# A change to a kernel

A Trainium2 kernel in raw Bass for eight cores. Each change is traced through the code before it is run; then its result is given, and at the end why.

## The inputs

From the reference program:

~~~python
D_MODEL = 1024
BATCH = 8
SEQ = 4096
DEPTH = 1
MIX_W = D_MODEL
FOX_W = MIX_W // 2
LRU_W = MIX_W - FOX_W
FOX_HEADS = 8
FOX_HD = FOX_W // FOX_HEADS
LRU_BLOCKS = 8
LRU_BW = LRU_W // LRU_BLOCKS
LRU_C = 8.0
CONV_K = 4
D_FF = 4 * D_MODEL
Q_BLOCK = 128
LN_EPS = 1e-5
DN_ALPHA = (2.0 * DEPTH) ** 0.25
DN_BETA = (8.0 * DEPTH) ** -0.25
Q_OFF = 0
K_OFF = Q_OFF + FOX_W
V_OFF = K_OFF + FOX_W
LX_OFF = V_OFF + FOX_W
LG_OFF = LX_OFF + LRU_W
FG_OFF = LG_OFF + LRU_W
IN_COLS = FG_OFF + FOX_HEADS
def setup_inputs(seed: int = 0) -> dict:
    key = jax.random.key(seed)
    ks = iter(jax.random.split(key, 32))
    f32 = jnp.float32
    def nrm(shape, scale):
        return jax.random.normal(next(ks), shape, f32) * scale
    d_in, d_ff = D_MODEL ** -0.5, D_FF ** -0.5
    x = jax.random.normal(next(ks), (BATCH, SEQ, D_MODEL), f32)
    w_in = nrm((DEPTH, D_MODEL, IN_COLS), d_in)
    w_in = w_in.at[:, :, V_OFF:V_OFF + FOX_W].multiply(DN_BETA)
    a0 = jax.random.uniform(next(ks), (DEPTH, LRU_W), f32, 0.9, 0.999)
    p = a0 ** (1.0 / LRU_C)
    lru_lambda = jnp.log(p) - jnp.log1p(-p)
    return {
        "x": x,
        "ffn1_w_gate": nrm((DEPTH, D_MODEL, D_FF), d_in),
        "ffn1_w_up": nrm((DEPTH, D_MODEL, D_FF), d_in),
        "ffn1_w_down": nrm((DEPTH, D_FF, D_MODEL), d_ff * DN_BETA),
        "ln1_g": 1.0 + nrm((DEPTH, D_MODEL), 0.02),
        "ln1_b": nrm((DEPTH, D_MODEL), 0.02),
        "w_in": w_in,
        "b_forget": 3.0 + nrm((DEPTH, FOX_HEADS), 0.1),
        "conv_w": nrm((DEPTH, CONV_K, LRU_W), CONV_K ** -0.5),
        "conv_b": nrm((DEPTH, LRU_W), 0.02),
        "rg_wa": nrm((DEPTH, LRU_BLOCKS, LRU_BW, LRU_BW), LRU_BW ** -0.5),
        "rg_ba": nrm((DEPTH, LRU_BLOCKS, LRU_BW), 0.02),
        "rg_wx": nrm((DEPTH, LRU_BLOCKS, LRU_BW, LRU_BW), LRU_BW ** -0.5),
        "rg_bx": nrm((DEPTH, LRU_BLOCKS, LRU_BW), 0.02),
        "lru_lambda": lru_lambda,
        "w_out": nrm((DEPTH, MIX_W, D_MODEL), (MIX_W ** -0.5) * DN_BETA),
        "ln2_g": 1.0 + nrm((DEPTH, D_MODEL), 0.02),
        "ln2_b": nrm((DEPTH, D_MODEL), 0.02),
        "ffn2_w_gate": nrm((DEPTH, D_MODEL, D_FF), d_in),
        "ffn2_w_up": nrm((DEPTH, D_MODEL, D_FF), d_in),
        "ffn2_w_down": nrm((DEPTH, D_FF, D_MODEL), d_ff * DN_BETA),
        "ln3_g": 1.0 + nrm((DEPTH, D_MODEL), 0.02),
        "ln3_b": nrm((DEPTH, D_MODEL), 0.02),
    }
~~~

## The kernel

This version passes the check below. Parts that the changes do not touch are left out, as marked.

~~~python
import collections
import math
import numpy as np
from contextlib import ExitStack
import concourse.bass as bass
import concourse.mybir as mybir
from concourse.bass_utils import run_bass_kernel_spmd
F32 = mybir.dt.float32
BF16 = mybir.dt.bfloat16
AF = mybir.ActivationFunctionType
ALU = mybir.AluOpType
D = 1024
S = 4096
DFF = 4096
T = 512
NT = S // T
NCH = S // 128
IN_COLS = 2568
ALPHA = 2.0 ** 0.25
LN_EPS = 1e-5
EPS_P = LN_EPS / (ALPHA * ALPHA)
C_FFN = 0.25 / ALPHA
C_MIX = 1.0 / ALPHA
NSLOT = 6
# ... lines 25 to 31 stand in the diff
    def din(name, shape):
        return nc.dram_tensor(name, list(shape), F32, kind="ExternalInput").ap()
    x_d = din("x", [S, D])
    xT_d = din("xT", [D, S])
    lng_d = [din("ln1_g", [1, D]), din("ln2_g", [1, D]), din("ln3_g", [1, D])]
    lnb_d = [din("ln1_b", [1, D]), din("ln2_b", [1, D]), din("ln3_b", [1, D])]
    wtl_d = din("w_tiles", [110, 128, 2048])
    wfg_d = din("w_fg", [128, 64])
    bf_d = din("b_forget", [1, 8])
    smallp_d = din("smallp", [128, 32])
    wa_d = din("rg_wa", [1, 8, 64, 64])
    wx_d = din("rg_wx", [1, 8, 64, 64])
    out_d = nc.dram_tensor("out", [S, D], F32, kind="ExternalOutput").ap()
    scr = nc.dram_tensor("wscr", [110, 128, 2048], BF16, kind="Internal").ap()
    def sb(name, shape, dt=F32):
        return stack.enter_context(nc.sbuf_tensor(name, list(shape), dt))
    def sem(name):
        return stack.enter_context(nc.semaphore(name))
    kT = sb("kT", [128, 4, S], BF16)
    Vf = sb("Vf", [128, VW], BF16)
    ws = sb("ws", [128, NSLOT, 2048], BF16)
    xres = sb("xres", [128, 2, 4, D])
    xT = sb("xTs", [128, 2, 8, T], BF16)
    hT = sb("hT", [128, 16, T], BF16)
    hT1 = Vf[:, 0:8192].rearrange("p (b n) -> p b n", b=16)
    qT = sb("qT", [128, 4, T], BF16)
    gel = sb("gel", [128, 4, T])
    lxu = sb("lxu", [128, 4 * (T + 3)])
    lx = lxu[:].rearrange("p (c n) -> p c n", c=4)
    lxu16 = lxu[:].bitcast(BF16)
    Pt = lxu16[:, 0:2048].rearrange("p (w e n) -> p w e n", w=2, e=2)
    foxT = lxu16[:, 2048:4096].rearrange("p (c n) -> p c n", c=4)
    wtmp = lxu[:, 0:1024].rearrange("p (w c n) -> p w c n", w=2, c=4)
    lruT = sb("lruT", [128, 4, T], BF16)
    lnp = sb("lnp", [128, 2, D])
    sg = sb("sg", [128, 2, T])
    xb = sg[:].rearrange("p a n -> p (a n)").bitcast(BF16).rearrange("p (w n) -> p w n", w=2)
    Ov = sb("Ov", [128, T])
    rs = sb("rs", [128, T])
    lru_u = Ov
    lru_r = rs
    lru_s = sb("lru_s", [128, T])
    lru_u16 = lru_s[:].bitcast(BF16)[:, 0:T]
    lru_g = sb("lru_g", [128, T])
# ... lines 76 to 81 stand in the diff
    wfg32 = sb("wfg32", [128, 8, 8])
    wfg = sb("wfg", [128, 8, 8], BF16)
    cumT = sb("cumT", [128, NCH, 8])
    biasT = sb("biasT", [128, NCH, 8])
    refbc = sb("refbc", [128, 8])
    smallp = sb("smallp_sb", [128, 32])
    lamc = sb("lamc", [128, 16])
    bfb = sb("bfb", [128, 8])
    fgz = sb("fgz", [128, 4, 8])
    fge = sb("fge", [128, 4, 8])
    fgs = sb("fgs", [128, 4, 8])
    state = sb("state", [128, 4])
    halo = sb("halo", [128, 4, 3])
    stat6 = sb("stat6", [128, 2, 4, 12])
    mv = sb("mv", [128, 2, 4, 2])
    rstd = sb("rstd", [128, 4])
    expo = sb("expo", [128, 1])
    pbig = stack.enter_context(nc.psum_tensor("pbig", [128, 8, 512], F32))
    def bank(b):
        return pbig[:, b, :]
# ... lines 102 to 112 stand in the diff
    s_c0 = sem("s_c0")
    s_const = sem("s_const")
    s_par = sem("s_par")
    s_zero = sem("s_zero")
    s_wcast = sem("s_wcast")
    s_lam = sem("s_lam")
    s_lamc = sem("s_lamc")
    s_stg = [sem("s_stg%d" % k) for k in range(NSTG)]
    s_cast = [sem("s_cast_dve"), sem("s_cast_act"), sem("s_cast_pool")]
    s_scr = [sem("s_scr%d" % k) for k in range(NSLOT)]
    s_ws = [sem("s_ws%d" % k) for k in range(NSLOT)]
    s_x0 = [[sem("s_x0_%d%d" % (p, h)) for h in range(2)] for p in range(2)]
    s_x = [sem("s_x%d" % p) for p in range(2)]
    s_ost = [sem("s_ost%d" % p) for p in range(2)]
    s_lnp = sem("s_lnp")
    s_g = sem("s_g")
    s_u = sem("s_u")
    s_dn = sem("s_dn")
    s_wdone = sem("s_wdone")
    s_wod = sem("s_wod")
# ... lines 133 to 139 left out
    s_y = sem("s_y")
    s_yo = sem("s_yo")
    s_stat = sem("s_stat")
    s_mv = sem("s_mv")
    s_ve2 = sem("s_ve2")
    s_rstd = sem("s_rstd")
    s_t1 = sem("s_t1")
    s_ln = sem("s_ln")
    s_xb = sem("s_xb")
    s_xt = sem("s_xt")
    s_ve = sem("s_ve")
    s_wd = sem("s_wd")
    s_fga = sem("s_fga")
    s_fge = sem("s_fge")
    s_fgl = sem("s_fgl")
    s_cum = sem("s_cum")
    s_bias = sem("s_bias")
    s_s = sem("s_s")
    s_p = sem("s_p")
    s_msk = sem("s_msk")
# ... lines 160 to 165 stand in the diff
    s_hs = sem("s_hs")
    s_cv = sem("s_cv")
    s_u16 = sem("s_u16")
    s_ga = sem("s_ga")
    s_ge = sem("s_ge")
    s_ae = sem("s_ae")
    s_gu = sem("s_gu")
    s_mx = sem("s_mx")
    s_sq = sem("s_sq")
    s_bt = sem("s_bt")
    s_sc = sem("s_sc")
    s_sta = sem("s_sta")
    s_lru = sem("s_lru")
    NPAR = 19 * 16
    def ford(k, i):
        if k == 0:
            return 0 if i == 0 else 2 * i - 1
        return 15 if i == 7 else 2 * i + 2
    def pj_wide(i, w):
        return 22 * i + (6 + w if w < 8 else 7 + w)
# ... lines 186 to 236 left out
    for i in range(NT - 1):
# ... lines 238 to 307 left out
    WG = [w_groups(pt) for pt in range(NT)]
    def wbank(pt, kind, idx):
        return (4 + WG[pt].index((kind, idx))) % 8
    def wait_evac(eng, pt, kind, idx):
        if kind == "t1":
            eng.wait_ge(s_xt, tp(1, pt, idx) + 1)
        elif kind == "t2":
            eng.wait_ge(s_xt, tp(2, pt - 1, idx) + 1)
        elif kind == "v":
            eng.wait_ge(s_ve, 4 * pt + idx + 1)
        elif kind == "fg":
            eng.wait_ge(s_fga, pt + 1)
        elif kind == "cum":
            eng.wait_ge(s_cum, 2 * pt + 2)
        else:
            eng.wait_ge(s_wd, 16 * pt + idx + 1)
    def wait_wfree(eng, pt, b):
        g = WG[pt]
        p = max(q for q in range(len(g)) if (4 + q) % 8 == b)
        wait_evac(eng, pt, *g[p])
    NJ = [4 * i + 4 for i in range(NT)]
    NU = [4 * n for n in NJ]
    U0 = [sum(NU[:i]) for i in range(NT)]
    A_START = [64 if i in (0, 7) else 2 for i in range(NT)]
    A_END = [90 if i == 0 else 184 for i in range(NT)]
    UT = [[A_START[i] + u * (A_END[i] - A_START[i]) // NU[i] for u in range(NU[i])] for i in range(NT)]
    FLUSH = [UT[i][-1] + 1 for i in range(NT)]
    def units_at(i, t):
        return [u for u in range(NU[i]) if UT[i][u] == t]
    def pair_end(i, c):
        u = (c + 1) * NJ[i]
        return UT[i][u] if u < NU[i] else FLUSH[i]
    def lru_t0(ph, i, c):
        return 16 * c if ph == "A" else (56, 72, 152, 168)[c]
    def lru_tile(ph, i):
        if ph == "A":
            return i if i in (0, 7) else None
        return i + 1 if i <= 5 else None
    def ln3_tile(ph, i):
        if ph == "A" and 1 <= i <= 6:
            return i - 1, 1
        if ph == "F" and i == 7:
            return 6, 40
        return None, 0
    def chunk_at(mh, r):
        return (mh + r // 4 if r < 64 else mh + 16 + (r - 64) // 4) if r % 4 == 0 else None
    def cast_ahead(eng, e_no, n, op):
        for m in range(0, LA + 1) if n == 0 else range(n + LA, n + LA + 1):
            if m >= NSEQ or new_of[m] < 0 or new_of[m] % 3 != e_no:
                continue
# ... lines 358 to 364 left out
    def tensor_program(pe):
# ... lines 366 to 368 left out
                pe.wait_ge(s_cast[o % 3], o // 3 + 1)
            else:
                pe.wait_ge(s_ws[m % NSLOT], 16 * ld_cnt[m])
            return m % NSLOT
        def qk(i, u):
            c, j = divmod(u, NJ[i])
            w = U0[i] + u
            if u == 0:
                pe.wait_ge(s_wd, 16 * i + 16)
                pe.wait_ge(s_ge, 8 * i + 8)
            else:
                pe.wait_ge(s_p, 2 * w)
            c0 = max(j - 4 * i, 0) * 128
            for e in range(2):
                p = slice(64 * e, 64 * e + 64)
                pe.matmul(bank(4 + e)[:, c0:T], lhsT=kT[p, c, j * 128:(j + 1) * 128], rhs=qT[p, c, c0:T],
                          start=True, stop=True).then_inc(s_s, 1)
        def pv(i, u):
            c, j = divmod(u, NJ[i])
            w = U0[i] + u
# ... lines 389 to 408 stand in the diff
            if c == 0:
                if i == 0:
                    pe.wait_ge(s_wcast, 3)
                wait_wfree(pe, i, 4)
                wait_wfree(pe, i, 5)
            else:
                pe.wait_ge(s_ge, 2 * g)
            pe.wait_ge(s_u16, g + 1)
            pe.matmul(bank(4), lhsT=wabd[:, c, :], rhs=lru_u16, start=True, stop=True).then_inc(s_ga, 1)
            pe.matmul(bank(5), lhsT=wxbd[:, c, :], rhs=lru_u16, start=True, stop=True).then_inc(s_ga, 1)
        def side(ph, i, t):
            li = lru_tile(ph, i)
            if li is not None:
                for c in range(4):
                    if t == lru_t0(ph, i, c) + 7:
                        lru_gates(li, c)
            if ph == "A":
                for u in units_at(i, t):
                    qk(i, u)
                    if u > 0:
# ... lines 429 to 431 left out
        def ffn(k, i, ph, pi):
# ... lines 433 to 446 left out
            for half in halves(k, i):
                mh = BASE["f", k, i, half]
                for r in range(96):
                    if ph is not None:
                        side(ph, pi, t)
                    if r < 64:
# ... lines 453 to 462 left out
                        for d4 in range(4):
# ... lines 464 to 469 left out
                            ins = pe.matmul(bank(b), lhsT=ws[:, sl, dc * 256 + (fc % 2) * 128:dc * 256 + (fc % 2 + 1) * 128],
                                            rhs=xT[:, par, dc, :], start=dc == 0, stop=dc == 7)
                        if q == 1:
                            ins.then_inc(s_g, 1)
                        elif q == 3:
                            ins.then_inc(s_u, 1)
                    else:
# ... lines 477 to 485 left out
                        for fcl in range(4):
                            fc = 4 * q + fcl
                            ins = pe.matmul(bank(tc), lhsT=hT[:, fc, tc * 128:(tc + 1) * 128],
                                            rhs=ws[:, sl, fcl * 512:(fcl + 1) * 512], start=fc == 0, stop=fc == 15)
                        if q == 3:
                            ins.then_inc(s_dn, 1)
                        elif tc == 3:
                            ins.then_inc(s_wdone, 1)
                    t += 1
        def ffn_both():
            for s_ix in range(32):
# ... lines 497 to 500 left out
                for up in range(2):
                    sl = weight(2 * (fc // 2) + up)
                    for dc in range(8):
                        if s_ix in (0, 2) and up == 0 and dc % 4 == 0:
                            pe.wait_ge(s_x0[tile][dc // 4], 16)
                        ins = pe.matmul(bank(bg + up), lhsT=ws[:, sl, dc * 256 + (fc % 2) * 128:dc * 256 + (fc % 2 + 1) * 128],
                                        rhs=xT[:, tile, dc, :], start=dc == 0, stop=dc == 7)
                    ins.then_inc(s_u if up else s_g, 1)
            for dh in range(2):
                for q in range(4):
                    sl = weight(16 + 4 * dh + q)
                    for tile in range(2):
                        for tc in range(4):
# ... lines 514 to 518 left out
                            for fcl in range(4):
                                fc = 4 * q + fcl
                                ins = pe.matmul(bank(b), lhsT=(hT1 if tile else hT)[:, fc, tc * 128:(tc + 1) * 128],
                                                rhs=ws[:, sl, fcl * 512:(fcl + 1) * 512], start=fc == 0, stop=fc == 15)
                            if q == 3:
                                ins.then_inc(s_dn, 1)
                            elif tile == 1 and tc == 3:
                                ins.then_inc(s_wdone, 1)
        def transposes(st, i, tc, b):
            o = tp(st, i, tc)
            pe.wait_ge(s_const, 1)
            pe.wait_ge(s_xb, o + 1)
            for dc in range(8):
                ins = pe.transpose(out=bank16(b)[:, dc * 128:(dc + 1) * 128], in_=xb[:, o % 2, dc * 128:(dc + 1) * 128],
                                   identity=identb[:])
            ins.then_inc(s_tp, 1)
        def out_proj(i):
            m = BASE["out", i]
            for dh in range(2):
                for cb in range(2):
                    sl = weight(m + 2 * dh + cb)
                    for tc in range(4):
                        b = 4 * (1 - dh) + tc
                        if cb == 0:
                            if dh == 0 and tc == 0:
# ... lines 544 to 551 stand in the diff
                        else:
                            pe.wait_ge(s_fox, 4 * i + 4)
                        for ml in range(4):
                            mc = 4 * (1 - cb) + ml
                            ins = pe.matmul(bank(b), lhsT=mixT(mc)[:, tc * 128:(tc + 1) * 128],
                                            rhs=ws[:, sl, ml * 512:(ml + 1) * 512], start=cb == 0 and ml == 0,
                                            stop=cb == 1 and ml == 3)
                        if cb == 1:
                            ins.then_inc(s_wo, 1)
                    if cb == 0:
                        ins.then_inc(s_wod, 1)
                    if cb == 0 and dh == 1 and i < 7:
                        for tc in range(2):
                            pe.wait_ge(s_yo, 8 * i + tc + 1)
                            transposes(1, i + 1, tc, 4 + tc)
        def projection(pt):
            m = BASE["in", pt]
            par = pt % 2
            for p, (kind, idx) in enumerate(WG[pt]):
                b = (4 + p) % 8
                if pt > 0 and p < 2:
# ... lines 573 to 581 left out
                if kind == "t1":
                    transposes(1, pt, idx, b)
                elif kind == "t2":
                    transposes(2, pt - 1, idx, b)
                elif kind == "v":
                    pe.wait_ge(s_xt, tp(1, pt, idx) + 1)
                    for dc in range(8):
                        sl = weight(m + dc // 4)
                        ins = pe.matmul(bank(b), lhsT=xT[:, par, dc, idx * 128:(idx + 1) * 128],
                                        rhs=ws[:, sl, (dc % 4) * 512:(dc % 4 + 1) * 512], start=dc == 0, stop=dc == 7)
                        if idx == 3 and dc == 3:
                            ins.then_inc(s_v0, 1)
                    ins.then_inc(s_pj, 1)
                elif kind == "fg":
                    if pt == 0:
                        pe.wait_ge(s_wcast, 1)
                    for tc in range(4):
                        for dc in range(8):
                            ins = pe.matmul(bank(b)[:, tc * 8:(tc + 1) * 8], lhsT=xT[:, par, dc, tc * 128:(tc + 1) * 128],
                                            rhs=wfg[:, dc, :], start=dc == 0, stop=dc == 7)
                    ins.then_inc(s_pj, 1)
                elif kind == "cum":
                    pe.wait_ge(s_fgl, pt + 1)
                    cums = bank(b)[:, 0:32].rearrange("p (t h) -> p t h", t=4)
                    cref = bank(b)[:, 32:40]
                    pe.matmul(cums, lhsT=tri[:], rhs=fgs[:], start=True, stop=False)
                    for t1 in range(3):
                        pe.matmul(cums[:, t1 + 1:4, :], lhsT=ones[:],
                                  rhs=fgs[:, t1, :].unsqueeze(1).to_broadcast([128, 3 - t1, 8]), start=False, stop=pt == 0 and t1 == 2)
                    if pt > 0:
                        pe.wait_ge(s_cum, 2 * pt)
                        pe.matmul(cums, lhsT=e127[:], rhs=cumT[:, 4 * pt - 1, :].unsqueeze(1).to_broadcast([128, 4, 8]),
                                  start=False, stop=True)
                    pe.matmul(cref, lhsT=ones[:], rhs=fgs[:, 0, :], start=True, stop=False)
                    ins = pe.matmul(cref, lhsT=ones[:], rhs=fgs[:, 1, :], start=False, stop=pt == 0)
                    if pt > 0:
                        ins = pe.matmul(cref, lhsT=e127[:], rhs=cumT[:, 4 * pt - 1, :], start=False, stop=True)
                    ins.then_inc(s_pj, 1)
                else:
                    sl = weight(m + 2 + idx // 2)
                    for dc in range(8):
                        ins = pe.matmul(bank(b), lhsT=ws[:, sl, dc * 256 + (idx % 2) * 128:dc * 256 + (idx % 2 + 1) * 128],
                                        rhs=xT[:, par, dc, :], start=dc == 0, stop=dc == 7)
                    ins.then_inc(s_pj, 1)
# ... lines 626 to 628 left out
        for i in range(NT):
# ... lines 630 to 637 left out
                out_proj(7)
                for tc in range(4):
                    pe.wait_ge(s_yo, 8 * 7 + tc + 1)
                    transposes(2, 7, tc, 4 + tc)
                ffn(1, 7, "F", 7)
    def scalar_program(act):
        def cast(n):
            cast_ahead(act, 1, n, act.copy)
        def exps(i, u):
            c, j = divmod(u, NJ[i])
            w = U0[i] + u
            if u == 0:
                act.wait_ge(s_bias, i + 1)
                act.wait_ge(s_lru, 4 * i + 4)
                act.wait_ge(s_hs, 4 * i + 4)
            c0 = max(j - 4 * i, 0) * 128
            for e in range(2):
                act.wait_ge(s_s, 2 * w + e + 1)
                act.activation(out=Pt[:, w % 2, e, c0:T], in_=bank(4 + e)[:, c0:T], func=AF.Exp, scale=0.125,
                               bias=biasT[:, j, 2 * c + e:2 * c + e + 1]).then_inc(s_p, 1)
# ... lines 658 to 664 stand in the diff
                act.wait_ge(s_lamc, 3)
            act.wait_ge(s_ga, 2 * g + 1)
            act.wait_ge(s_sc, g)
            act.activation(out=lru_r[:], in_=bank(4), func=AF.Tanh, scale=0.5, bias=lamc[:, 8 + c:9 + c]).then_inc(s_ge, 1)
            act.wait_ge(s_ga, 2 * g + 2)
            act.wait_ge(s_lru, g)
            act.activation(out=lru_g[:], in_=bank(5), func=AF.Tanh, scale=0.5, bias=lamc[:, 12 + c:13 + c]).then_inc(s_ge, 1)
            act.wait_ge(s_ge, 2 * g + 1)
            act.activation(out=lru_s[:], in_=lru_r[:], func=AF.Exp, scale=lamc[:, 4 + c:5 + c],
                           bias=lamc[:, 4 + c:5 + c]).then_inc(s_ae, 1)
            act.wait_ge(s_ae, 2 * g + 1)
            act.activation(out=lru_r[:], in_=lru_r[:], func=AF.Exp, scale=lamc[:, c:c + 1],
                           bias=lamc[:, c:c + 1]).then_inc(s_ae, 1)
        def lru_root(i, c):
            g = 4 * i + c
            act.wait_ge(s_mx, g + 1)
            act.activation(out=lru_s[:], in_=lru_s[:], func=AF.Sqrt, bias=1.0, scale=1.0).then_inc(s_sq, 1)
        def side(ph, i, t):
            li = lru_tile(ph, i)
            if li is not None:
# ... lines 685 to 689 left out
            if ph == "A":
                for u in units_at(i, t):
                    exps(i, u)
                for c in range(4):
                    if t == pair_end(i, c):
                        out_copy(i, c)
        def ffn(k, i, ph, pi):
            f = ford(k, i)
            t = 0
            for half in halves(k, i):
                for r in range(96):
# ... lines 701 to 705 left out
                    if r < 64 and r % 4 == 1:
                        fc = r // 4
                        act.wait_ge(s_g, EB[f, half] + fc + 1)
                        act.activation(out=sg[:, fc % 2, :], in_=bank(2 * (fc % 2)), func=AF.Tanh, scale=0.5).then_inc(s_th, 1)
                    t += 1
        def ffn_both():
            for s_ix in range(32):
                if s_ix % 2 == 0:
                    cast(s_ix // 2)
                act.wait_ge(s_g, s_ix + 1)
                if s_ix >= 2:
                    act.wait_ge(s_h, s_ix - 1)
                act.activation(out=sg[:, s_ix % 2, :], in_=bank(2 * (s_ix % 4)), func=AF.Tanh, scale=0.5).then_inc(s_th, 1)
            for n in range(16, 24):
                cast(n)
        def evac_t(st, i, tc, b):
            act.wait_ge(s_tp, tp(st, i, tc) + 1)
            act.copy(out=xT[:, i % 2, :, tc * 128:(tc + 1) * 128],
                     in_=bank16(b).rearrange("p (d n) -> p d n", d=8)).then_inc(s_xt, 1)
        def projection(pt):
            m = BASE["in", pt]
            for p, (kind, idx) in enumerate(WG[pt]):
                b = (4 + p) % 8
                if kind == "t1":
                    if idx < 2:
                        cast(m + idx)
                    evac_t(1, pt, idx, b)
                elif kind == "t2":
# ... lines 734 to 740 stand in the diff
                elif kind == "wide":
                    if idx % 2 == 0:
                        cast(m + 2 + idx // 2)
                    if idx == 4:
                        act.wait_ge(s_fge, pt + 1)
                        act.activation(out=fgs[:], in_=fge[:], func=AF.Ln, bias=1.0).then_inc(s_fgl, 1)
                    act.wait_ge(s_pj, pj_wide(pt, idx))
                    c = idx % 4
                    if idx < 4:
                        act.copy(out=lx[:, c, 3:3 + T], in_=bank(b)).then_inc(s_wd, 1)
                    elif idx < 8:
                        act.activation(out=gel[:, c, :], in_=bank(b), func=AF.Gelu_apprx_tanh).then_inc(s_wd, 1)
                    elif idx < 12:
                        act.copy(out=qT[:, c, :], in_=bank(b)).then_inc(s_wd, 1)
                    else:
                        act.copy(out=kT[:, c, pt * T:(pt + 1) * T], in_=bank(b)).then_inc(s_wd, 1)
        ffn_both()
        ffn(0, 0, None, 0)
        act.wait_ge(s_par, NPAR)
        act.activation(out=lamc[:, 0:4], in_=smallp[:, 28:32], func=AF.Exp, scale=-1.0).then_inc(s_lam, 1)
# ... lines 761 to 763 left out
        for i in range(NT):
# ... lines 765 to 776 left out
    def vector_program(dve):
# ... lines 778 to 780 left out
            for tc in range(4):
                dve.wait_ge(s_stat, 8 * ST[st, i] + 4 + tc + 1)
                dve.bn_aggr(out=mv[:, i % 2, tc, :], in_=stat6[:, i % 2, tc, :]).then_inc(s_mv, 1)
        def norm_a(st, i, tc):
            q = 4 * LN[st, i] + tc
            xs = xres[:, i % 2, tc, :]
            dve.wait_ge(s_lnp, 32 * (LN[st, i] + 1))
            dve.wait_ge(s_mv, q + 1)
            dve.scalar_tensor_tensor(out=xs, in0=xs, scalar=mv[:, i % 2, tc, 0:1], in1=lnp[:, 0, :],
                                     op0=ALU.subtract, op1=ALU.mult).then_inc(s_t1, 1)
        def norm_b(st, i, tc):
            q = 4 * LN[st, i] + tc
            xs = xres[:, i % 2, tc, :]
            dve.wait_ge(s_t1, q + 1)
            dve.wait_ge(s_rstd, LN[st, i] + 1)
            dve.scalar_tensor_tensor(out=xs, in0=xs, scalar=rstd[:, tc:tc + 1], in1=lnp[:, 1, :],
                                     op0=ALU.mult, op1=ALU.add).then_inc(s_ln, 1)
        def norm(st, i, tc):
            norm_a(st, i, tc)
            norm_b(st, i, tc)
        def row_sums(i, c):
# ... lines 802 to 814 stand in the diff
            if k == 0:
                dve.wait_ge(s_hal, g + 1)
                dve.wait_ge(s_wd, 16 * i + c + 1)
                dve.wait_ge(s_fox, 4 * i)
                dve.wait_ge(s_gu, g)
                dve.tensor_scalar(out=lru_u[:], in0=lx[:, c, 0:T], scalar1=smallp[:, c * 4:c * 4 + 1],
                                  scalar2=smallp[:, 16 + c:17 + c], op0=ALU.mult, op1=ALU.add).then_inc(s_cv, 1)
            else:
                dve.wait_ge(s_cv, 4 * g + k)
                dve.scalar_tensor_tensor(out=lru_u[:], in0=lx[:, c, k:k + T], scalar=smallp[:, c * 4 + k:c * 4 + k + 1],
                                         in1=lru_u[:], op0=ALU.mult, op1=ALU.add).then_inc(s_cv, 1)
        def conv_cast(i, c):
            g = 4 * i + c
            dve.wait_ge(s_cv, 4 * g + 4)
            dve.wait_ge(s_sc, g)
            dve.tensor_copy(out=lru_u16, in_=lru_u[:]).then_inc(s_u16, 1)
        def lru_in(i, c):
            g = 4 * i + c
            dve.wait_ge(s_ge, 2 * g + 2)
            dve.scalar_tensor_tensor(out=lru_g[:], in0=lru_g[:], scalar=1.0, in1=lru_u[:],
                                     op0=ALU.add, op1=ALU.mult).then_inc(s_gu, 1)
            dve.wait_ge(s_ae, 2 * g + 1)
            dve.tensor_scalar(out=lru_s[:], in0=lru_s[:], scalar1=-1.0, scalar2=-1.0, op0=ALU.mult, op1=ALU.max).then_inc(s_mx, 1)
        def lru_scan(i, c):
# ... lines 839 to 848 left out
            dve.tensor_copy(out=state[:, c:c + 1], in_=lru_g[:, T - 1:T]).then_inc(s_sta, 1)
# ... lines 850 to 852 left out
        def side(ph, i, t):
# ... lines 854 to 856 left out
                    aggregate(3, ni)
                for tc in range(4):
                    if t == t0 + 1 + 6 * tc:
                        norm_a(3, ni, tc)
                    if t == t0 + 4 + 6 * tc:
                        norm_b(3, ni, tc)
            li = lru_tile(ph, i)
            if li is not None:
                for c in range(4):
                    o = t - lru_t0(ph, i, c)
                    if 0 <= o < 4:
                        conv(li, c, o)
                    elif o == 4:
                        conv_cast(li, c)
                    elif o == 8:
                        lru_in(li, c)
                    elif o == 13:
                        lru_scan(li, c)
            if ph == "A":
                for c in range(4):
# ... lines 877 to 885 stand in the diff
            par = i % 2
            t = 0
            for half in halves(k, i):
                for r in range(96):
                    n = chunk_at(BASE["f", k, i, half], r)
                    if n is not None:
                        cast(n)
                    if ph is not None:
                        side(ph, pi, t)
                    if r < 64:
                        fc, q = divmod(r, 4)
                        e = EB[f, half] + fc
                        if q == 2:
                            dve.wait_ge(s_th, e + 1)
                            dve.scalar_tensor_tensor(out=sg[:, fc % 2, :], in0=sg[:, fc % 2, :], scalar=1.0, in1=bank(2 * (fc % 2)),
                                                     op0=ALU.add, op1=ALU.mult).then_inc(s_w, 1)
                        elif q == 3:
                            dve.wait_ge(s_w, e + 1)
                            dve.wait_ge(s_u, e + 1)
                            dve.tensor_tensor(out=hT[:, fc, :], in0=sg[:, fc % 2, :], in1=bank(2 * (fc % 2) + 1),
                                              op=ALU.mult).then_inc(s_h, 1)
                    else:
                        dh, dd = divmod(r - 64, 16)
                        q, tc = divmod(dd, 4)
                        if q == 3:
# ... lines 911 to 915 left out
                            dve.scalar_tensor_tensor(out=xs, in0=bank(tc), scalar=C_FFN, in1=xs, op0=ALU.mult, op1=ALU.add).then_inc(s_y, 1)
# ... lines 917 to 920 left out
        def ffn_both():
            for s_ix in range(32):
# ... lines 923 to 927 left out
                dve.scalar_tensor_tensor(out=sg[:, s_ix % 2, :], in0=sg[:, s_ix % 2, :], scalar=1.0, in1=bank(bg),
# ... lines 929 to 931 left out
                dve.tensor_tensor(out=(hT1 if tile else hT)[:, fc, :], in0=sg[:, s_ix % 2, :], in1=bank(bg + 1),
                                  op=ALU.mult).then_inc(s_h, 1)
            for dh in range(2):
                for q in range(4):
                    cast(16 + 4 * dh + q)
                for tile in range(2):
                    if dh == 0:
                        dve.wait_ge(s_x[tile], 16)
                    for tc in range(4):
                        xs = xres[:, tile, tc, dh * 512:(dh + 1) * 512]
                        dve.wait_ge(s_dn, 8 * dh + 4 * tile + tc + 1)
                        dve.scalar_tensor_tensor(out=xs, in0=bank(4 * tile + tc), scalar=C_FFN, in1=xs,
                                                 op0=ALU.mult, op1=ALU.add).then_inc(s_y, 1)
        def out_add(i, dh):
            for tc in range(4):
# ... lines 947 to 949 left out
                dve.scalar_tensor_tensor(out=xs, in0=bank(4 * (1 - dh) + tc), scalar=C_MIX, in1=xs,
# ... lines 951 to 953 left out
        def forget(pt):
            dve.wait_ge(s_pj, 22 * pt + 5)
            dve.tensor_tensor(out=fgz[:], in0=bank(wbank(pt, "fg", 0))[:, 0:32].rearrange("p (t h) -> p t h", t=4),
                              in1=bfb[:].unsqueeze(1).to_broadcast([128, 4, 8]), op=ALU.add).then_inc(s_fga, 1)
        def cumulate(pt):
# ... lines 959 to 961 left out
            dve.tensor_copy(out=cumT[:, 4 * pt:4 * pt + 4, :],
                            in_=bank(b)[:, 0:32].rearrange("p (t h) -> p t h", t=4)).then_inc(s_cum, 1)
            dve.tensor_copy(out=refbc[:], in_=bank(b)[:, 32:40]).then_inc(s_cum, 1)
            dve.wait_ge(s_cum, 2 * pt + 2)
            dve.tensor_tensor(out=biasT[:, 0:nj, :], in0=cumT[:, 0:nj, :], in1=refbc[:].unsqueeze(1).to_broadcast([128, nj, 8]),
# ... lines 967 to 992 left out
        for i in range(NT):
# ... lines 994 to 1031 left out
    def gpsimd_program(pool):
        def cast(n):
            cast_ahead(pool, 2, n, pool.tensor_copy)
        def inv_std(st, i):
            l = LN[st, i]
            pool.wait_ge(s_mv, 4 * l + 4)
            if l > 0:
                pool.wait_ge(s_ln, 4 * l)
            pool.tensor_scalar(out=rstd[:], in0=mv[:, i % 2, :, 1], scalar1=EPS_P, scalar2=1.0,
                               op0=ALU.add, op1=ALU.mult).then_inc(s_ve2, 1)
            pool.wait_ge(s_ve2, l + 1)
            pool.tensor_tensor(out=rstd[:], in0=rstd[:], in1=expo[:, 0:1].to_broadcast([128, 4]), op=ALU.pow).then_inc(s_rstd, 1)
        def to_bf16(st, i):
            for tc in range(4):
                o = tp(st, i, tc)
                pool.wait_ge(s_ln, 4 * LN[st, i] + tc + 1)
                if o >= 2:
                    pool.wait_ge(s_tp, o - 1)
                pool.tensor_copy(out=xb[:, o % 2, :], in_=xres[:, i % 2, tc, :]).then_inc(s_xb, 1)
        def mask(i, u):
            c, j = divmod(u, NJ[i])
            w = U0[i] + u
            if j >= 4 * i:
                c0 = (j - 4 * i) * 128
                blk = Pt[:, w % 2, :, c0:c0 + 128]
# ... lines 1057 to 1062 stand in the diff
            if i > 0:
                pool.wait_ge(s_hs, g - 3)
            else:
                pool.wait_ge(s_zero, 2)
            pool.tensor_copy(out=lx[:, c, 0:3], in_=halo[:, c, :]).then_inc(s_hal, 1)
            pool.wait_ge(s_hal, g + 1)
            pool.tensor_copy(out=halo[:, c, :], in_=lx[:, c, T:T + 3]).then_inc(s_hs, 1)
        def lru_drive(i, c):
            g = 4 * i + c
            pool.wait_ge(s_sq, g + 1)
            pool.wait_ge(s_gu, g + 1)
            pool.tensor_tensor(out=lru_s[:], in0=lru_s[:], in1=lru_g[:], op=ALU.mult).then_inc(s_bt, 1)
        def load_xt(i):
            for hf in range(2):
                pool.dma_start(out=xT[:, i % 2, 4 * hf:4 * hf + 4, :],
                               in_=xT_d[512 * hf:512 * hf + 512, i * T:(i + 1) * T].rearrange("(d p) t -> p d t", p=128)
                               ).then_inc(s_x0[i % 2][hf], 16)
        def side(ph, i, t):
            ni, t0 = ln3_tile(ph, i)
            if ni is not None and t == t0:
                inv_std(3, ni)
            li = lru_tile(ph, i)
            if li is not None:
                for c in range(4):
                    o = t - lru_t0(ph, i, c)
                    if o == 0:
                        halo_in(li, c)
                    elif o == 10:
                        lru_drive(li, c)
# ... lines 1092 to 1097 stand in the diff
        def ffn(k, i, ph, pi):
            t = 0
            for half in halves(k, i):
                for r in range(96):
                    n = chunk_at(BASE["f", k, i, half], r)
                    if n is not None:
                        cast(n)
                    if ph is not None:
                        side(ph, pi, t)
                    t += 1
        def ffn_both():
            for n in range(24):
                cast(n)
        load_xt(0)
        pool.memset(identb[:], 1.0)
# ... lines 1113 to 1119 stand in the diff
        pool.affine_select(out=identb[:], in_=identb[:], pattern=[[1, 128]], compare_op=ALU.is_equal, fill=0.0, base=0, channel_multiplier=-1)
        pool.affine_select(out=tri[:], in_=tri[:], pattern=[[1, 128]], compare_op=ALU.is_ge, fill=0.0, base=0, channel_multiplier=-1)
        pool.affine_select(out=e127[:], in_=e127[:], pattern=[[0, 128]], compare_op=ALU.is_equal, fill=0.0, base=-127,
                           channel_multiplier=1).then_inc(s_const, 1)
        pool.wait_ge(s_x0[0][1], 16)
        load_xt(1)
        ffn_both()
        ffn(0, 0, None, 0)
        inv_std(1, 0)
        cast(BASE["in", 0])
        cast(BASE["in", 0] + 1)
# ... lines 1131 to 1136 stand in the diff
                for e in range(4):
                    cast(BASE["out", i] + e)
                m = BASE["in", i + 1]
                inv_std(1, i + 1)
                to_bf16(1, i + 1)
                cast(m)
                cast(m + 1)
                inv_std(2, i)
                for e in range(2):
                    cast(m + 2 + e)
# ... lines 1147 to 1152 stand in the diff
                ffn(1, 6, "A", 7)
                inv_std(2, 7)
                to_bf16(2, 7)
                ffn(1, 7, "F", 7)
                inv_std(3, 7)
    def sync_program(sp):
        def store(m):
            if 0 <= m < NSEQ and kept[m]:
                o = new_of[m]
                sp.wait_ge(s_cast[o % 3], o // 3 + 1)
                sp.dma_start(out=scr[seq[m][0]], in_=ws[:, m % NSLOT, :]).then_inc(s_scr[m % NSLOT], 16)
        def pump(m):
            o = new_of[m]
            if o >= 0:
                if o >= NSTG:
                    sp.wait_ge(s_cast[o % 3], o // 3)
                if m == 2:
                    sp.wait_ge(s_x0[0][1], 16)
                sp.dma_start(out=stg_ap(o % NSTG), in_=wtl_d[seq[m][0]].rearrange("p (a n) -> p a n", a=4)).then_inc(s_stg[o % NSTG], 16)
            else:
# ... lines 1173 to 1189 left out
        def load_x(i):
            if i >= 2:
                sp.wait_ge(s_ost[i % 2], 64 * (i // 2))
            sp.dma_start(out=xres[:, i % 2, :, :],
                         in_=x_d[i * T:(i + 1) * T, :].rearrange("(c p) d -> p c d", p=128)).then_inc(s_x[i % 2], 16)
        def store_out(i):
            for tc in range(4):
                sp.wait_ge(s_ln, 4 * LN[3, i] + tc + 1)
                sp.dma_start(out=out_d[i * T + tc * 128:i * T + (tc + 1) * 128, :],
# ... lines 1199 to 1231 left out
        def params():
            sp.wait_ge(s_c0, 1)
            for c in range(4):
                for hf in range(2):
                    p = slice(hf * 64, (hf + 1) * 64)
# ... lines 1237 to 1252 left out
        for i in range(NT):
# ... lines 1254 to 1269 left out
        for p in range(2):
            sp.wait_ge(s_ost[p], 64 * (NT // 2))
# ... lines 1272 to 1280 left out
def _pack_small(conv_w, conv_b, rg_ba, rg_bx, lru_lambda):
# ... lines 1282 to 1286 left out
    sp[:, 16:20] = np.asarray(conv_b, np.float32)[0].reshape(4, 128).T
    sp[:, 20:24] = np.asarray(rg_ba, np.float32)[0].reshape(4, 128).T
    sp[:, 24:28] = np.asarray(rg_bx, np.float32)[0].reshape(4, 128).T
    sp[:, 28:32] = np.asarray(lru_lambda, np.float32)[0].reshape(4, 128).T
    return sp
def _tile_weights(wg, wu, wd, win, wout):
    def cols(w, c0):
        return w[:, c0:c0 + 256].reshape(8, 128, 256).transpose(1, 0, 2).reshape(128, 2048)
    def rows(w, r0, c0):
        return w[r0:r0 + 512, c0:c0 + 512].reshape(4, 128, 512).transpose(1, 0, 2).reshape(128, 2048)
    tiles = []
    for k in range(2):
# ... lines 1299 to 1305 left out
        if k == 0:
            for a in range(2):
                tiles.append(rows(win, a * 512, 1024))
            for c0 in (1536, 1792, 2048, 2304, 0, 256, 512, 768):
                tiles.append(cols(win, c0))
# ... lines 1311 to 1315 left out
def kernel(x, ffn1_w_gate, ffn1_w_up, ffn1_w_down, ln1_g, ln1_b, w_in, b_forget,
# ... lines 1317 to 1332 left out
    for b in range(8):
        m = dict(shared)
        m["x"] = xs[b]
        m["xT"] = np.ascontiguousarray(xs[b].T)
# ... lines 1337 to 1339 left out
~~~

## The check

Each version is built for the chip and then run in the instruction-level simulator with its race detector on. The run must end, and the outputs must be finite and agree with the reference within bounds. A version can fail by a data race, a semaphore race, a deadlock, NaN or inf, wrong values, a read of memory that it has not written, or a refusal by the build. The simulator fills memory that was never written with NaN and refuses most reads of bytes that still belong to an earlier tile.

## Change 1, to the kernel above

~~~diff
--- before.py
+++ after.py
@@ -25,7 +25,8 @@
 NSTG = 3
 LA = 3
 NTICK = 192
-VW = NCH * 512 + 64
+VB = 528
+VW = NCH * VB
 def build_program():
     nc = bass.Bass("TRN2", target_bir_lowering=False)
     stack = ExitStack()
@@ -76,6 +77,7 @@
     identb = sb("identb", [128, 128], BF16)
     tri = sb("tri", [128, 128])
     ones = sb("ones", [128, 128])
+    sums = sb("sums", [128, T])
     e127 = sb("e127", [128, 128])
     wabd = sb("wabd", [128, 4, 128], BF16)
     wxbd = sb("wxbd", [128, 4, 128], BF16)
@@ -102,11 +104,13 @@
     def bank16(b):
         return pbig[:, b, :].bitcast(BF16)
     def vblk(j):
-        return Vf[:, j * 512:(j + 1) * 512]
+        return Vf[:, j * VB:(j + 1) * VB].rearrange("p (h n) -> p h n", h=8)[:, :, 0:64]
+    def vwin(j, c, e):
+        return Vf[:, j * VB + 132 * c + 2 * e:j * VB + 132 * c + 2 * e + 128]
     def stg_ap(s_):
         if s_ == 0:
             return kT[:, :, 3072:4096].bitcast(F32)
-        return Vf[:, (8 + 8 * s_) * 512:(16 + 8 * s_) * 512].bitcast(F32).rearrange("p (a n) -> p a n", a=4)
+        return Vf[:, VW - 4096 * (3 - s_):VW - 4096 * (2 - s_)].bitcast(F32).rearrange("p (a n) -> p a n", a=4)
     def mixT(mc):
         return foxT[:, mc, :] if mc < 4 else lruT[:, mc - 4, :]
     CAT = {("f", 0): 0, "in": 48, "out": 58, ("f", 1): 62}
@@ -160,6 +164,8 @@
     s_pv = sem("s_pv")
     s_ova = sem("s_ova")
     s_ovd = sem("s_ovd")
+    s_one = sem("s_one")
+    s_rs = sem("s_rs")
     s_ri = sem("s_ri")
     s_fox = sem("s_fox")
     s_hal = sem("s_hal")
@@ -389,20 +395,17 @@
             if u == 0:
                 wait_wfree(pe, i, 6)
                 wait_wfree(pe, i, 7)
-                pe.wait_ge(s_const, 1)
+                pe.wait_ge(s_one, i + 1)
             elif j == 0:
-                pe.wait_ge(s_ova, 4 * i + c)
-                pe.wait_ge(s_ovd, 4 * i + c)
+                pe.wait_ge(s_ova, 2 * (4 * i + c))
+                pe.wait_ge(s_ovd, 2 * (4 * i + c))
             pe.wait_ge(s_p, 2 * w + 2)
             if j >= 4 * i:
                 pe.wait_ge(s_msk, 16 * i + 4 * c + (j - 4 * i) + 1)
             c0 = max(j - 4 * i, 0) * 128
             for e in range(2):
-                pe.matmul(bank(6)[64 * e:64 * e + 64, c0:T], lhsT=vblk(j)[:, (2 * c + e) * 64:(2 * c + e + 1) * 64],
-                          rhs=Pt[:, w % 2, e, c0:T], start=j == 0, stop=j == NJ[i] - 1)
-            for e in range(2):
-                ins = pe.matmul(bank(7)[64 * e:64 * e + 64, c0:T], lhsT=Vf[:, VW - 64:VW],
-                                rhs=Pt[:, w % 2, e, c0:T], start=j == 0, stop=j == NJ[i] - 1)
+                ins = pe.matmul(bank(6 + e)[:, c0:T], lhsT=vwin(j, c, e), rhs=Pt[:, w % 2, e, c0:T],
+                                start=j == 0, stop=j == NJ[i] - 1)
             ins.then_inc(s_pv, 1)
         def lru_gates(i, c):
             g = 4 * i + c
@@ -544,8 +547,8 @@
                                 pe.wait_ge(s_lru, 4 * i + 4)
                                 pe.wait_ge(s_p, 2 * (U0[i] + NU[i]))
                             elif dh == 0 and tc == 2:
-                                pe.wait_ge(s_ova, 4 * i + 4)
-                                pe.wait_ge(s_ovd, 4 * i + 4)
+                                pe.wait_ge(s_ova, 2 * (4 * i + 4))
+                                pe.wait_ge(s_ovd, 2 * (4 * i + 4))
                             elif dh == 1:
                                 f = ford(0, i + 1) if i < 7 else ford(1, 6)
                                 pe.wait_ge(s_y, YB[f, 1] + 4 + tc + 1)
@@ -658,7 +661,9 @@
         def out_copy(i, c):
             act.wait_ge(s_pv, U0[i] + (c + 1) * NJ[i])
             act.wait_ge(s_fox, 4 * i + c)
-            act.copy(out=Ov[:], in_=bank(6)).then_inc(s_ova, 1)
+            for e in range(2):
+                p = slice(64 * e, 64 * e + 64)
+                act.copy(out=Ov[p, :], in_=bank(6 + e)[p, :]).then_inc(s_ova, 1)
         def lru_acts(i, c):
             g = 4 * i + c
             if g == 0:
@@ -734,7 +739,7 @@
                     evac_t(2, pt - 1, idx, b)
                 elif kind == "v":
                     act.wait_ge(s_pj, 22 * pt + idx + 1)
-                    act.copy(out=vblk(4 * pt + idx), in_=bank(b)).then_inc(s_ve, 1)
+                    act.copy(out=vblk(4 * pt + idx), in_=bank(b).rearrange("p (h n) -> p h n", h=8)).then_inc(s_ve, 1)
                 elif kind == "fg":
                     act.wait_ge(s_fga, pt + 1)
                     act.activation(out=fge[:], in_=fgz[:], func=AF.Exp, scale=-1.0).then_inc(s_fge, 1)
@@ -802,13 +807,14 @@
             dve.wait_ge(s_pv, U0[i] + (c + 1) * NJ[i])
             dve.wait_ge(s_fox, 4 * i + c)
             dve.wait_ge(s_sc, 4 * i + 4)
-            dve.tensor_copy(out=rs[:], in_=bank(7)).then_inc(s_ovd, 1)
+            dve.tensor_copy(out=sums[64:96, :], in_=bank(6)[64:96, :]).then_inc(s_ovd, 1)
+            dve.tensor_copy(out=sums[32:64, :], in_=bank(7)[32:64, :]).then_inc(s_ovd, 1)
         def inverse(i, c, hf):
-            dve.wait_ge(s_ovd, 4 * i + c + 1)
+            dve.wait_ge(s_rs, 32 * (4 * i + c + 1))
             dve.reciprocal(out=rs[:, hf * 256:(hf + 1) * 256], in_=rs[:, hf * 256:(hf + 1) * 256]).then_inc(s_ri, 1)
         def finish(i, c):
             dve.wait_ge(s_ri, 2 * (4 * i + c) + 2)
-            dve.wait_ge(s_ova, 4 * i + c + 1)
+            dve.wait_ge(s_ova, 2 * (4 * i + c + 1))
             dve.tensor_tensor(out=foxT[:, c, :], in0=Ov[:], in1=rs[:], op=ALU.mult).then_inc(s_fox, 1)
         def conv(i, c, k):
             g = 4 * i + c
@@ -877,9 +883,9 @@
                     o = t - pair_end(i, c)
                     if o == 0:
                         row_sums(i, c)
-                    elif o == 1 or o == 2:
-                        inverse(i, c, o - 1)
-                    elif o == 3:
+                    elif o == 5 or o == 6:
+                        inverse(i, c, o - 5)
+                    elif o == 7:
                         finish(i, c)
         def ffn(k, i, ph, pi):
             f = ford(k, i)
@@ -1057,6 +1063,15 @@
                 pool.wait_ge(s_p, 2 * w + 2)
                 pool.affine_select(out=blk, in_=blk, pattern=[[0, 2], [1, 128]], compare_op=ALU.is_ge, fill=0.0,
                                    base=0, channel_multiplier=-1).then_inc(s_msk, 1)
+        def spread_sums(i, c):
+            g = 4 * i + c
+            pool.wait_ge(s_ovd, 2 * g + 2)
+            pool.wait_ge(s_fox, g)
+            pool.dma_start(out=rs[0:64, :], in_=sums[64:65, :].unsqueeze(1).to_broadcast([1, 64, T])).then_inc(s_rs, 16)
+            pool.dma_start(out=rs[64:128, :], in_=sums[63:64, :].unsqueeze(1).to_broadcast([1, 64, T])).then_inc(s_rs, 16)
+        def v_ones(i):
+            pool.wait_ge(s_ve, 4 * i + 4)
+            pool.memset(Vf[:, 4 * i * VB:(4 * i + 4) * VB].rearrange("p (c n) -> p c n", c=16)[:, :, 64:66], 1.0).then_inc(s_one, 1)
         def halo_in(i, c):
             g = 4 * i + c
             pool.wait_ge(s_wd, 16 * i + c + 1)
@@ -1092,6 +1107,9 @@
             if ph == "A":
                 for u in units_at(i, t):
                     mask(i, u)
+                for c in range(4):
+                    if t == pair_end(i, c):
+                        spread_sums(i, c)
             if ph == "F" and i <= 5 and t == 162:
                 pool.wait_ge(s_u, 32 * (ford(1, i) + 1))
                 load_xt(i + 2)
@@ -1113,7 +1131,6 @@
         pool.memset(tri[:], 1.0)
         pool.memset(ones[:], 1.0)
         pool.memset(e127[:], 1.0)
-        pool.memset(Vf[:, VW - 64:VW], 1.0)
         pool.memset(expo[:, 0:1], -0.5)
         pool.memset(wtmp, 0.0).then_inc(s_c0, 1)
         pool.wait_ge(s_c0, 1)
@@ -1131,6 +1148,7 @@
         to_bf16(1, 0)
         for e in range(8):
             cast(BASE["in", 0] + 2 + e)
+        v_ones(0)
         for i in range(NT):
             if i < 7:
                 ffn(0, i + 1, "A", i)
@@ -1147,6 +1165,7 @@
                 to_bf16(2, i)
                 for e in range(6):
                     cast(m + 4 + e)
+                v_ones(i + 1)
                 if i < 6:
                     ffn(1, i, "F", i)
             else:
~~~

### Trace

1. Hunks in order.
- `VB = 528`, `VW = NCH * VB` = 16896: Vf widens from 16448 bf16 columns.
- `sums` [128, 512] fp32 is new.
- `vblk` becomes eight heads at pitch 66. `vwin` is new. `stg_ap` is rebased to the end of Vf.
- `s_one` and `s_rs` are new semaphores.
- `pv`: one 128-row matmul per head into banks 6 and 7. The s_const wait becomes s_one, and s_ova/s_ovd counts double.
- `out_proj` waits double. `out_copy` becomes two half copies. The V evacuation takes a 3-D view.
- `row_sums` writes `sums` by two copies, `inverse` waits s_rs, `finish` waits the doubled s_ova.
- The DVE schedule moves `inverse` from offsets 1, 2 to 5, 6 and `finish` from 3 to 7.
- GpSimd gains `spread_sums` and `v_ones`, and loses the ones memset at the end of Vf.

2. Vf geometry. Pair c of block j starts at 528j + 132c: head 2c in columns 0..63, ones in 64..65 (`[:, :, 64:66]` with 16 groups of 132), head 2c+1 in 66..129. `vwin` with e=0 covers 0..127: output rows 0..63 are the head and 64..65 the sum. With e=1 it covers 2..129: rows 62..63 are the sum and 64..127 the head. Columns 130..131 are never written; are they read? The highest column read is 129, so no.

3. Extraction. Ov takes bank 6 rows 0..63 and bank 7 rows 64..127. `sums` takes bank 6 rows 64..95 and bank 7 rows 32..63. ScalarE and VectorE can read one bank together here; is that a collision? On bank 6 they use quadrants 0-1 against 2, and on bank 7 quadrants 2-3 against 1. The Trainium skill's PSUM page states that different quadrants of one bank ran clean. Rows 64 and 63 of `sums` are the two row sums, and the DMAs send them to rs[0:64] and rs[64:128] correctly.

4. Staging. stg 1 is columns 8704..12799 and stg 2 is 12800..16895, each 4096 bf16 = 2048 fp32. hT1 ends at 8192. No overlap. stg 1 starts inside block 16, which belongs to tile 4, far behind tile 0.

5. Space, in bytes per partition.
- kT 32768, Vf 33792, ws 24576, xres 32768, xT and hT 16384 each: 156672.
- qT 4096, gel 8192, lxu 8240, lruT 4096, lnp 8192, sg 4096: 193584.
- Ov, rs, lru_s and lru_g at 2048 each: 201776.
- identb, tri, ones, sums, e127, wabd and wxbd: 5888, giving 207664. The remaining small buffers come to about 3600, giving about 211270.
- About 208 KiB is usable, so the sum fits by about 1.5 KB.

6. `v_ones(0)` waits s_ve 4. Could Pool block something needed by V? The casts before it already cover the "in" tiles and `to_bf16(1, 0)` precedes it, so nothing ScalarE's V copies need lies behind it. `pv` waits s_one i + 1, which follows s_ve, so the V writes and the ones are both covered.

7. `spread_sums`, g = 4i + c: it waits s_ovd 2g+2, which follows row_sums' s_sc wait, so rs is free of the scan. It also waits s_fox g. Two DMAs add 32, and `inverse` waits 32(g+1), the full count of both. The next pair's DMAs follow s_fox, so no increments from two pairs mix. The destination is [64, T] and the source [1, 64, T]; the Trainium skill does not say whether the builder takes unequal ranks, so that stays open.

8. Schedule of the moved offsets: does every `finish(i, c)` on VectorE come before `row_sums(i, c+1)`? The latter holds `dve.wait_ge(s_fox, 4 * i + c)` for its own c, and the only printed increment of s_fox is in `finish`, on the same in-order VectorE stream.

9. Tile 0: A_START 64, `A_END = [90 if i == 0`, NJ 4, NU 16, so UT[u] = 64 + 26u // 16.
- c=0: u=4, 104 // 16 = 6, tick 70.
- c=1: u=8, 208 // 16 = 13, tick 77.
- c=2: u=12, 312 // 16 = 19, tick 83.
- c=3: FLUSH = 64 + 390 // 16 + 1 = 89.

10. Trip through ticks 70 to 84.
- Tick 70: `row_sums(0, 0)` waits s_fox 0.
- Ticks 75 and 76: the two inverses. Tick 77: the loop visits c=0 first, so `finish(0, 0)` (o = 7) is issued and s_fox will reach 1. Then c=1 has o = 0, and `row_sums(0, 1)` waits s_fox 1. This passes by loop order.
- Ticks 82 and 83: c=1 gets o = 5 and 6, both inverses.
- Tick 83 also: c=2 has o = 0, so `row_sums(0, 2)` waits s_fox 2. `finish(0, 1)` has o = 7 only at tick 84, behind that wait on the same queue. s_fox stays at 1.

11. Can anything else release it? ScalarE's `out_copy(0, 2)` and Pool's `spread_sums(0, 2)` also wait s_fox 2; neither increments it. VectorE waits for its own later instruction. With the old offset 3, `finish(0, 1)` fell at tick 80, before 83, so the old version ran.

12. Second place: `finish(0, 3)` needs tick 89 + 7 = 96. Were `ffn(0, 1, "A", 0)` to run one half only, its ticks would end at 95 and that call would never be emitted, leaving `pe.wait_ge(s_fox, 4 * i + 4)` unmet. The body of `halves` is left out, so this is only supporting.

13. Other tiles: i=1 has 32 units over 182 ticks, about 45 per pair; i=7 has 120 ticks, 30 per pair. The gap of 7 fits there, so only tile 0 is too tight.

14. Weighing: layout, quadrants, DMA counts and space hold on the printed lines. The rank of the DMA source is a lesser, open build risk. The self-wait at tick 83 of tile 0 happens on every schedule, early in the run and before any output is stored. The forecast is a deadlock: VectorE stops at `row_sums(0, 2)` with s_fox at 1, and Pool, ScalarE and TensorE stop behind it.

Verdict before the run: it deadlocks (chance of passing: 3 in 100).

### Result

The version deadlocked.

~~~text
DeadlockException: Deadlock detected!
simulate(): machine quiescent with 5 timeline(s) still parked — deadlock:
  Core 0: DVE waits for an instruction of its own.
  Core 0: DVE is stuck at I-27507 (EventSemaphore, just before kernel.py:810): s_fox (Sem172) is 1 and must be >= 2. DVE I-27513 (TensorTensor, kernel.py:818) would add 1, but comes 6 instructions after this wait, on the same engine; 29 more instructions would add to it.
  Core 0: PE is stuck at I-2250 (EventSemaphore, just after kernel.py:390): s_ova (Sem167) is 4 and must be >= 6. ACT I-22671 (TensorCopy, kernel.py:666) would add 1, but comes 1 instruction after I-22670, where ACT is stuck; 59 more instructions would add to it.
  Core 0: PL is stuck at I-32855 (EventSemaphore, just before kernel.py:1070): s_ovd (Sem168) is 4 and must be >= 6. DVE I-27509 (TensorCopy, kernel.py:810) would add 1, but comes 2 instructions after I-27507, where DVE is stuck; 59 more instructions would add to it.
  Core 0: SP is stuck at I-34188 (EventSemaphore, just before kernel.py:1182): s_cast_act (Sem111) is 23 and must be >= 24. ACT I-22675 (TensorCopy, kernel.py:370) would add 1, but comes 5 instructions after I-22670, where ACT is stuck; 33 more instructions would add to it.
  Core 0: ACT is stuck at I-22670 (EventSemaphore, just before kernel.py:666): s_fox (Sem172) is 1 and must be >= 2. DVE I-27513 (TensorTensor, kernel.py:818) would add 1, but comes 6 instructions after I-27507, where DVE is stuck; 29 more instructions would add to it.
~~~

## Trying a fix

Steps 10 and 11 found it: DVE sits before `kernel.py:810` with s_fox at 1, needing 2, while I-27513, `finish(0, 1)`, stands six instructions behind. Offset 7 exceeds the 6-tick gap. Step 12's bound also counts: tick 89 + 7 likely leaves the phase, so `finish` needs a smaller offset.

~~~diff
--- before.py
+++ after.py
@@ -884,7 +884,7 @@
                     if o == 0:
                         row_sums(i, c)
-                    elif o == 5 or o == 6:
-                        inverse(i, c, o - 5)
-                    elif o == 7:
+                    elif o == 3 or o == 4:
+                        inverse(i, c, o - 3)
+                    elif o == 5:
                         finish(i, c)
         def ffn(k, i, ph, pi):
~~~

With `finish` at offset 5, tile 0 issues it at ticks 75, 82, 88 and 94; the next `row_sums` come at 77, 83 and 89, and 94 stays inside a 96-tick phase. `inverse` still waits for the full s_rs count, so data order does not rest on the offset. s_fox at 1 shows that the first spread completed. What remains is a hidden race on Vf, `sums` or the PSUM quadrants, which the printed waits seem to cover. Chance of passing: 85 in 100.

The patched version passed the check.

The patched version passed, so the run confirms that with `finish` at offset 5 VectorE no longer waits behind itself; it was not run on a chip. For tile 0, `finish` at ticks 75, 82, 88 and 94 cures the fault on the printed schedule. The single hunk leaves every wait, and the change, in place. It gives up two ticks between `row_sums` and the first `inverse`, in all tiles. That tick 96 leaves the phase was a guess at the left-out `halves`, marked likely.

## Why change 1 failed

The rule that decides: an engine's wait has to be met by instructions ahead of it in its own queue or by other engines. It comes from the code and the message; the Trainium skill's PSUM page calls the VectorE queue strict FIFO, so a chip would hang too (not run). The passing kernel had the same wait; `elif o == 3:` protected it, as `finish` at ticks 73, 80 and 86 preceded the next `row_sums` at 77, 83 and 89.

The message also implies a second loss: the value of s_fox, the named add and the further ones make 31, not 32, whereas those of s_ova make 64. The missing one is likely `finish(0, 3)`. Its rule: a call keyed to a tick is emitted only if the loop reaches that tick. Before the change it was due at 89 + 3 = 92.

The trace in hindsight. The forecast was right, by the true cause, and step 10 decided it. Recounted, one clause is false: step 2 says that columns 130..131 are never written, but hT1 and the staging buffers also write those bytes of Vf in nearly all blocks; only the V copies and `v_ones` leave them alone. Its conclusion stands, since `vwin` reads no column past 129. Step 12 rested on the left-out body of `halves` and called itself only supporting. The first message favours it, so the lost `finish(0, 3)` is likely a second fault; the patched version places it at 89 + 5 = 94, before 96, and passed. The open doubt of step 7 over the rank of the DMA source is settled for the build and the simulator: both versions built, and the patched version passed. The space sum of step 5, recounted over the printed buffers as 211268 of about 212,800 bytes, also fits.

To carry over. When a change delays a step in a hand-timed schedule, compare the new offset with the smallest gap between successive starts, for the shortest tile, and with the last tick of the loop; the next start may wait on that step in the same in-order queue.
